# A change to a kernel

A Trainium2 kernel in Tile. Each change is traced through the code before it is run; then its result is given, and at the end why.

## The inputs

From the reference program:

~~~python
D_MODEL = 1024
BATCH = 1
SEQ = 512
DEPTH = 2
EXPAND = 2
D_INNER = EXPAND * D_MODEL
CHUNK = 128
NORM_EPS = 1e-6
S5_WIDTH = D_INNER // 2
S5_GROUP = 16
S5_GROUPS = S5_WIDTH // S5_GROUP
S5_STATE = 64
SSD_WIDTH = D_INNER - S5_WIDTH
SSD_HEAD_DIM = 64
SSD_HEADS = SSD_WIDTH // SSD_HEAD_DIM
SSD_GROUPS = 2
SSD_REP = SSD_HEADS // SSD_GROUPS
SSD_STATE = 128
SSD_CONV = 4
SSD_CONV_DIM = SSD_WIDTH + 2 * SSD_GROUPS * SSD_STATE
AB_PROJ = D_INNER + S5_WIDTH + SSD_CONV_DIM + SSD_HEADS
RET_HEADS = 4
RET_QK_DIM = D_MODEL // RET_HEADS
RET_V_DIM = D_INNER // RET_HEADS
RET_PROJ = 2 * RET_HEADS * RET_QK_DIM + 2 * D_INNER
ROPE_BASE = 10000.0
N_EVEN = (DEPTH + 1) // 2
N_ODD = DEPTH // 2
kernel_name = 's5_ssd_retention_hybrid'
F32 = jnp.float32
_first_inputs = setup_inputs
_narrow_inputs = setup_inputs
~~~

The reference program's inputs, by name, type and shape:

~~~text
x: float32 [1, 512, 1024]
layer_norm_w: float32 [2, 1024]
ab_w_in: float32 [1, 1024, 4624]
s5_lam_re: float32 [1, 64, 64]
s5_lam_im: float32 [1, 64, 64]
s5_log_dt: float32 [1, 64]
s5_b_re: float32 [1, 64, 64, 16]
s5_b_im: float32 [1, 64, 64, 16]
s5_c_re: float32 [1, 64, 16, 64]
s5_c_im: float32 [1, 64, 16, 64]
s5_d: float32 [1, 1024]
s5_glu_w: float32 [1, 1024, 1024]
s5_glu_b: float32 [1, 1024]
ssd_conv_w: float32 [1, 4, 1536]
ssd_conv_b: float32 [1, 1536]
ssd_dt_bias: float32 [1, 16]
ssd_a_log: float32 [1, 16]
ssd_d: float32 [1, 16]
ssd_norm_w: float32 [1, 1024]
ab_w_out: float32 [1, 2048, 1024]
ret_w_in: float32 [1, 1024, 6144]
ret_gn_w: float32 [1, 2048]
ret_gn_b: float32 [1, 2048]
ret_w_out: float32 [1, 2048, 1024]
final_norm_w: float32 [1024]
~~~

## The kernel

This version passes the check below. Parts that the changes do not touch are left out, as marked.

~~~python
import math
from contextlib import ExitStack, contextmanager
import numpy as np
import concourse.bass as bass
import concourse.tile as tile
from concourse import mybir
from concourse.masks import make_identity
from concourse._compat import with_exitstack
F32 = mybir.dt.float32
F32R = mybir.dt.float32r
I32 = mybir.dt.int32
AF = mybir.ActivationFunctionType
ALU = mybir.AluOpType
P = 128
SEQ = 512
D = 1024
KD = D // P
EPS = 1e-6
NC4 = SEQ // P
T5 = 8
NK = SEQ // T5
BUFS = {'x': 16, 'v': 17, 'm': 20, 's': 4, 'p': 5, 'f': 8}
POOL_P = ((1, 1), (2, 1), (3, 1))
WARM = 11
SPLIT = [f"z{m}" for m in range(16)] + [f"u{m}" for m in range(2, 8)]
SILU_Z = tuple(range(8, 16))
GELU_P = ()
AX, AZ = 200, 600
KEEP = (2, 3)
POOL_Z = (7,)
VEC_X = ((0, 0), (1, 0), (0, 1), (1, 1))
ORDER = """x8 x10 d0 x9 x11 q0 x0 x1 x2 x3 e0 b0 x4 x5 x6 x7 w0 a0 s0 u2 u3 k0 b1 s1 z0 z1 a1 c0 s2 z2 z3 u4 u5 k1 b2
 s3 z4 z5 a2 c1 z6 z7 n0 n1 u6 u7 k2 b3 a3 c2 o0 o1 z8 z9 z10 z11 k3 o2 o3 c3 z12 z13 z14 z15 o4 o5 p0 p1 p2 p3 o6 o7 p4 p5 p6 p7"""
MAGIC = 12582912.0
LOG2E = 1.4426950408889634
LN2_HI = 0.693359375
LN2_LO = -2.12194440e-4
TWO_PI_1 = 6.28125
TWO_PI_2 = 0.0019350051879882812
TWO_PI_3 = 2.0 * math.pi - 6.28125 - 0.0019350051879882812
@with_exitstack
def trunk_kernel(ctx: ExitStack, tc: tile.TileContext, a: dict, out: bass.AP):
    nc = tc.nc
    vec, act, pool, pe, sp = nc.vector, nc.scalar, nc.gpsimd, nc.tensor, nc.sync
    cp = ctx.enter_context(tc.tile_pool(name="cp", bufs=1))
    wq = ctx.enter_context(tc.tile_pool(name="wq", bufs=2))
    hp = ctx.enter_context(tc.tile_pool(name="hp", bufs=1))
    wp = ctx.enter_context(tc.tile_pool(name="wp", bufs=2))
    tp = ctx.enter_context(tc.tile_pool(name="tp", bufs=1))
    sv = ctx.enter_context(tc.tile_pool(name="sv", bufs=1))
    sm = ctx.enter_context(tc.tile_pool(name="sm", bufs=1))
    pp = ctx.enter_context(tc.tile_pool(name="pp", bufs=4, space=bass.MemoryType.PSUM))
    dp = ctx.enter_context(tc.tile_pool(name="dp", bufs=1, space=bass.MemoryType.DRAM))
    def acc(name):
        return pp.tile([P, 512], F32, name=name, tag="acc", bufs=3)
    def aux(name, tag="a"):
        return pp.tile([P, 512], F32, name=name, tag=tag, bufs=2 if tag == "a" else 3)
    def const(name, shape, src=None):
        t = cp.tile(shape, F32, name=name)
        if src is not None:
            sp.dma_start(t, src)
        return t
    wcount = [0]
    wdma = {}
    def after(name):
        return tc.issue_after(wdma[name])
    @contextmanager
    def rank(v):
        old = tc.cur_priority
        tc.cur_priority = v
        yield
        tc.cur_priority = old
    def rank_w():
        wcount[0] += 1
        return rank(-2000000 + 20 * wcount[0])
    def rank_e():
        return rank(-1000000 + 20 * wcount[0])
    def ld_w(src, name, halves=1, ahead=0):
        raw = wp.tile([P, KD, P], F32, name=name + "w", tag="raw", bufs=3)
        with rank(tc.cur_priority - ahead):
            wdma[name] = sp.dma_start(raw, src).ins
        return split_w(raw, name, halves)
    def split_w(raw, name, halves=1):
        h = wq.tile([P, KD, P], F32R, name=name + "h", tag="wh", bufs=2)
        lo = wq.tile([P, KD, P], F32R, name=name + "l", tag="wl", bufs=2)
        n = KD // halves
        with rank_w():
            for k in range(0, KD, n):
                act.activation(h[:, k:k + n], raw[:, k:k + n], AF.Copy)
                vec.tensor_tensor(lo[:, k:k + n], raw[:, k:k + n], h[:, k:k + n].bitcast(F32), op=ALU.subtract)
        return h, lo
    def mm3(ps, w, xh, xl, ks=range(KD), start=True, stop=True):
        wh, wl = w
        ks = list(ks)
        for i, k in enumerate(ks):
            pe.matmul(ps, wh[:, k, :], xh[k], start=start and i == 0, stop=False)
            pe.matmul(ps, wh[:, k, :], xl[k], start=False, stop=False)
            pe.matmul(ps, wl[:, k, :], xh[k], start=False, stop=stop and i == len(ks) - 1)
    def split(src, th, tl):
        act.activation(th, src, AF.Copy)
        vec.tensor_tensor(tl, src, th.bitcast(F32), op=ALU.subtract)
    lnw = const("lnw", [P, 2, KD])
    ident = cp.tile([P, P], F32, name="ident")
    make_identity(nc, ident)
    ones = cp.tile([P, 1], F32, name="ones")
    vec.memset(ones, 1.0)
    def rsqrt_col(parts, n, name):
        r = sm.tile([P, 8], F32, name=name, tag="rs_col", bufs=2)
# ... lines 109 to 113 left out
        vec.tensor_scalar(y.bitcast(I32), ms.bitcast(I32), 1, None, op0=ALU.logical_shift_right)
        vec.tensor_scalar(ms8, ms, -1.0 / 8192, None, op0=ALU.mult)
        vec.tensor_scalar(y.bitcast(I32), y.bitcast(I32), -1.0, 1597463007.0, op0=ALU.mult, op1=ALU.add)
        vec.scalar_tensor_tensor(t, y, y, ms, op0=ALU.mult, op1=ALU.mult)
        vec.scalar_tensor_tensor(u, t, -3.0, y, op0=ALU.add, op1=ALU.mult)
        vec.scalar_tensor_tensor(t, u, u, ms, op0=ALU.mult, op1=ALU.mult)
        vec.scalar_tensor_tensor(y, t, -12.0, u, op0=ALU.add, op1=ALU.mult)
        vec.scalar_tensor_tensor(t, y, y, ms8, op0=ALU.mult, op1=ALU.mult)
        vec.scalar_tensor_tensor(u, t, 768.0 / 8192, y, op0=ALU.add, op1=ALU.mult)
        return u
    def rsqrt_small(y, ss, n, name, w=4):
        ms = sm.tile([P, w], F32, name=name + "ms", tag="rs_ms", bufs=2, padded_shape=[P, 4])
        vec.tensor_scalar(ms, ss, 1.0 / n, EPS, op0=ALU.mult, op1=ALU.add)
        yi = sm.tile([P, w], I32, name=name + "yi", tag="rs_yi", bufs=2, padded_shape=[P, 4])
        vec.tensor_scalar(yi, ms.bitcast(I32), 1, None, op0=ALU.logical_shift_right)
        vec.tensor_scalar(yi, yi, -1.0, 1597463007.0, op0=ALU.mult, op1=ALU.add)
        cur = yi.bitcast(F32)
        for it in range(3):
            t = sm.tile([P, w], F32, name=f"{name}t{it}", tag="rs_t", bufs=2, padded_shape=[P, 4])
# ... lines 133 to 136 left out
    def rstd(sqs, n, name, bc):
        ps = aux(name + "ps")
        for c in range(NC4):
            for i, s in enumerate(sqs):
                pe.matmul(ps[:, c:c + 1], s[:, c * P:(c + 1) * P], ones,
                          start=i == 0, stop=i == len(sqs) - 1)
        y = sm.tile([P, 4], F32, name=name + "y", tag="rs_y", bufs=4)
        rsqrt_small(y, ps[:, 0:4], n, name)
        pb = aux(name + "pb")
        for c in range(NC4):
            pe.transpose(pb[:, c * P:(c + 1) * P], y[:, c:c + 1].broadcast_to([P, P]), ident)
        act.activation(bc, pb, AF.Copy)
        return y
    def t(tag, name, dt=F32, n=SEQ):
        return (hp if tag in ("x", "m") else tp).tile([P, n], dt, name=name, tag=tag, bufs=BUFS[tag], padded_shape=[P, SEQ + 4 if tag == "p" else SEQ])
    def f(name, shape, dt=F32):
        return tp.tile(shape, dt, name=name, tag="f", bufs=BUFS["f"])
    def big(name, shape):
        return tp.tile(shape, F32, name=name, tag="big", bufs=1)
    hT = []
    def layer0():
        sq = []
        xn = [t("v" if k == KD - 1 else "x", f"xn{k}") for k in range(KD)]
        xs = [t("m", f"x{k}") for k in range(KD)]
        xh, xl = [], []
        wr = [0]
        def ld_raw(src, name, ahead=0):
            tag = ("raw", "wh", "wl")[wr[0] % 3]
            wr[0] += 1
            raw = (wp if tag == "raw" else wq).tile([P, KD, P], F32, name=name + "w", tag=tag, bufs=3 if tag == "raw" else 2)
            wcount[0] += 1
            with rank(tc.cur_priority - ahead):
                wdma[name] = sp.dma_start(raw, src).ins
            return raw
        def mm1(ps, raw, x):
            for k in range(KD):
                pe.matmul(ps, raw[:, k, :], x[k], start=k == 0, stop=k == KD - 1)
        def proj(src, name, tag="acc", ahead=0):
            ps = acc(name) if tag == "acc" else aux(name, tag)
            if name in SPLIT:
                mm3(ps, ld_w(src, name, ahead=ahead), xh, xl)
            else:
                mm1(ps, ld_raw(src, name, ahead), xn)
            return ps
        warm = aux("warm", "b")
        with rank(-4000000):
            for i in range(WARM):
                pe.matmul(warm[:, 0:P], ones.broadcast_to([P, P]), ones.broadcast_to([P, P]), start=True, stop=True)
            act.activation(sv.tile([P, 1], F32, name="warm_act"), ones, AF.Copy)
        rbc = cp.tile([P, SEQ], F32, name="rbc0")
        with rank(-3000000):
            s5pr = t("m", "s5p", n=192).rearrange("p (i w) -> p i w", w=64)
            sp.dma_start(s5pr, a["s5p"])
            sp.dma_start(lnw, a["lnw"])
            w0 = []
            for k in range(KD):
                sp.dma_start(xs[k], a["xT"][k])
                if k == 0:
                    w0 += [ld_raw(a["w_u"][m], f"u{m}") for m in range(1)]
            w0 += [ld_raw(a["w_u"][m], f"u{m}") for m in range(1, 2)]
            for k in range(KD):
                q = t("p", f"xq{k}")
                act.activation(q, xs[k], AF.Square)
                act.activation(xs[k], xs[k], AF.Identity, scale=lnw[:, 0, k:k + 1])
                if k:
                    vec.tensor_tensor(sq[0], sq[0], q, op=ALU.add)
                sq.append(q)
            pu = [acc(f"u{m}") for m in range(2)]
            for k in range(KD):
                pe.matmul(pu[0], w0[0][:, k, :], xs[k], start=k == 0, stop=k == KD - 1)
            rstd(sq[:1], D, "rs0", rbc)
            mm1(pu[1], w0[1], xs)
            for k in range(KD):
                vec.tensor_tensor(xn[k], xs[k], rbc, op=ALU.mult)
        tri = const("tri", [P, P], a["tri"])
        hpar = const("hpar", [P, 2, 16], a["hpar"])
        cvw = const("cvw", [P, 12, 5], a["cvw"])
        chp = const("chp", [P, 4, KD], a["chp"])
        s5 = {}
        u_d = dp.tile([T5, D, NK], F32, name="u_d")
        def parts(_):
            for k in range(KD):
                h, lo = t("x", f"xh{k}", F32R), t("x", f"xl{k}", F32R)
                split(xn[k], h, lo)
                xh.append(h), xl.append(lo)
        def s5_in(m):
            ps = proj(a["w_u"][m], f"u{m}") if m > 1 else pu[m]
            with rank_e():
                us = t("p", f"us{m}")
                ud, sd = us.rearrange("p (t k) -> p t k", t=T5), ps.rearrange("p (k t) -> p t k", t=T5)
                if m > 1:
                    act.activation(ud, sd, AF.Copy)
                else:
                    vec.tensor_tensor(ud, sd, rbc.rearrange("p (k t) -> p t k", t=T5), op=ALU.mult)
                sp.dma_start(u_d[:, m * P:(m + 1) * P, :].rearrange("t c k -> c t k"),
                             us.rearrange("p (t k) -> p t k", t=T5))
        def s5_begin(_):
            s5.update(s5_params(s5pr))
            s5_setup(s5)
        s5_in(0)
        s5_in(1)
        sA = [P, NC4, 16]
        dtn = sv.tile(sA, F32, name="dtn")
        dda = sv.tile(sA, F32, name="dda")
        def steps(_):
            ps_dt = acc("dt")
            raw = wp.tile([P, KD, 16], F32, name="dtw", tag="raw", bufs=3, padded_shape=[P, KD, P])
            sp.dma_start(raw, a["w_dt"])
            for k in range(KD):
                pe.matmul(ps_dt[0:16], raw[:, k], xn[k], start=k == 0, stop=k == KD - 1)
            vT = t("s", "vT")[0:16]
            dtt = t("s", "dtt")[:, 0:384].rearrange("p (i c h) -> p i c h", i=6, c=NC4)
            with rank_e():
                act.activation(vT, ps_dt[0:16], AF.Copy)
            ps_v = aux("ps_v")
            for c in range(NC4):
                pe.transpose(ps_v[:, c * 16:(c + 1) * 16], vT[:, c * P:(c + 1) * P], ident[0:16, 0:16])
            v = dtt[:, 0]
            vec.tensor_tensor(v, ps_v[:, 0:64].rearrange("p (c i) -> p c i", c=NC4),
                              hpar[:, 0, :].unsqueeze(1).broadcast_to(sA), op=ALU.add)
            e = dtt[:, 1]
            vec.scalar_tensor_tensor(e, v, -1.0, v, op0=ALU.mult, op1=ALU.max)
            act.activation(e, e, AF.Exp, scale=-1.0)
            ea = sv.tile([P, 16], F32, name="ea")
# ... lines 261 to 273 left out
            vec.scalar_tensor_tensor(dtn, q, 2.0, v, op0=ALU.mult, op1=ALU.add)
            vec.scalar_tensor_tensor(dda, dtn, -1.0, ea.unsqueeze(1).broadcast_to(sA), op0=ALU.mult, op1=ALU.mult)
        nacs = sv.tile(sA, F32, name="nacs")
        dcd = sv.tile([P, 3, NC4, 16], F32, name="dcd")
        ds, cd, ec = dcd[:, 0], dcd[:, 1], dcd[:, 2]
        at_d = dp.tile([NC4, 16, P], F32, name="at_d")
        def decay(_):
            ps_a = aux("ps_a")
            pe.matmul(ps_a[:, 0:64], tri, dda.rearrange("p c h -> p (c h)"), start=True, stop=True)
            pe.matmul(ps_a[:, 64:128], ones.broadcast_to([P, P]), dda.rearrange("p c h -> p (c h)"), start=True, stop=True)
            vec.tensor_scalar(nacs.rearrange("p c h -> p (c h)"), ps_a[:, 0:64], -1.0, None, op0=ALU.mult)
            vec.tensor_tensor(ds.rearrange("p c h -> p (c h)"), ps_a[:, 64:128], nacs.rearrange("p c h -> p (c h)"), op=ALU.add)
            vec.tensor_copy(cd.rearrange("p c h -> p (c h)"), ps_a[:, 64:128])
            vec.tensor_copy(ec.rearrange("p c h -> p (c h)"), ps_a[:, 0:64])
            dcf = dcd.rearrange("p i c h -> p (i c h)")
            act.activation(dcf, dcf, AF.Exp)
            vec.tensor_tensor(ds, ds, dtn, op=ALU.mult)
            ps_at = aux("ps_at")
            for c in range(NC4):
                pe.matmul(ps_at[0:16, c * P:(c + 1) * P], dda[:, c, :], tri, start=True, stop=True)
            aT = t("s", "aT")[0:16].rearrange("p (c l) -> p c l", c=NC4)
            vec.tensor_copy(aT.rearrange("p c l -> p (c l)"), ps_at[0:16])
            sp.dma_start(at_d.rearrange("c h l -> h c l"), aT)
        xbc = [None] * 12
        def conv(m):
            ps = proj(a["w_xbc"][m], f"xbc{m}", ahead=AX)
            g = t("v", f"cva{m}")
            with rank_e():
                act.activation(g, ps, AF.Identity, scale=cvw[:, m, 3:4], bias=cvw[:, m, 4:5])
                for j in range(2, -1, -1):
                    d = 3 - j
                    vec.scalar_tensor_tensor(g[:, d:], ps[:, 0:SEQ - d], cvw[:, m, j:j + 1], g[:, d:],
                                             op0=ALU.mult, op1=ALU.add)
            act.activation(g, g, AF.Silu)
            xbc[m] = g
        prev = [None, None]
        def ssd(c):
            yb, bT, cT = xbc[0:8], xbc[8:10], xbc[10:12]
            cs = slice(c * P, (c + 1) * P)
            ps_cb = aux(f"cb{c}", "b")
            for gr in range(2):
                pe.matmul(ps_cb[:, gr * P:(gr + 1) * P], bT[gr][:, cs], cT[gr][:, cs], start=True, stop=True)
            cbn = t("s", f"cbn{c}").rearrange("p (i g l) -> p i g l", i=2, g=2)
            cbm, bn = cbn[:, 0], cbn[:, 1]
            vec.tensor_tensor(cbm, ps_cb[:, 0:256].rearrange("p (g l) -> p g l", g=2),
                              tri.unsqueeze(1).broadcast_to([P, 2, P]), op=ALU.mult)
            if c < NC4 - 1:
                ps_b = aux(f"pb{c}", "b")
                for gr in range(2):
                    pe.transpose(ps_b[:, gr * P:(gr + 1) * P], bT[gr][:, cs], ident)
                act.activation(bn.rearrange("p g l -> p (g l)"), ps_b[:, 0:256], AF.Copy)
            for gr in range(2):
                hs = slice(8 * gr, 8 * gr + 8)
                xdt = t("v", f"xdt{c}{gr}").rearrange("p (h d) -> p h d", d=64)
                ps_x = aux(f"px{c}{gr}", "b")
                for i in range(4):
                    pe.transpose(ps_x[:, i * P:(i + 1) * P], xbc[4 * gr + i][:, cs], ident)
                vec.tensor_tensor(xdt, ps_x.rearrange("p (h d) -> p h d", d=64),
                                  dtn[:, c, hs].unsqueeze(2).broadcast_to([P, 8, 64]), op=ALU.mult)
                if c < NC4 - 1:
                    xds = t("v", f"xds{c}{gr}")
                    vec.tensor_tensor(xds.rearrange("p (h d) -> p h d", d=64), ps_x.rearrange("p (h d) -> p h d", d=64),
                                      ds[:, c, hs].unsqueeze(2).broadcast_to([P, 8, 64]), op=ALU.mult)
                    ps_s = aux(f"st{c}{gr}", "b")
                    pe.matmul(ps_s, bn[:, gr, :], xds, start=True, stop=True)
                if c > 0:
                    ps_o = aux(f"yo{c}{gr}", "b")
                    pe.matmul(ps_o, cT[gr][:, cs], prev[gr], start=True, stop=True)
                    yo = t("v", f"yos{c}{gr}")
                    vec.tensor_tensor(yo.rearrange("p (h d) -> p h d", d=64), ps_o.rearrange("p (h d) -> p h d", d=64),
                                      ec[:, c, hs].unsqueeze(2).broadcast_to([P, 8, 64]), op=ALU.mult)
                dec = tp.tile([P, 8, P], F32, name=f"dec{c}{gr}", tag="g", bufs=3)
                sp.dma_start(dec, at_d[c, hs, :].partition_broadcast(P))
                for i in range(8):
                    act.activation(dec[:, i, :], dec[:, i, :], AF.Abs, bias=nacs[:, c, 8 * gr + i:8 * gr + i + 1])
                act.activation(dec, dec, AF.Exp, scale=-1.0)
                vec.tensor_tensor(dec, dec, cbm[:, gr, :].unsqueeze(1).broadcast_to([P, 8, P]), op=ALU.mult)
                ps_y = aux(f"y{c}{gr}", "b")
                for pr in range(4):
                    if c > 0:
                        pe.matmul(ps_y[:, pr * P:(pr + 1) * P], yo[:, pr * P:(pr + 1) * P], ident, start=True, stop=False)
                    for hh in range(2):
                        i = 2 * pr + hh
                        pe.matmul(ps_y[64 * hh:64 * hh + 64, pr * P:(pr + 1) * P], xdt[:, i, :], dec[:, i, :],
                                  start=c == 0, stop=True)
                for pr in range(4):
                    m = 4 * gr + pr
                    vec.scalar_tensor_tensor(yb[m][:, cs], xbc[m][:, cs], chp[:, 0, m:m + 1],
                                             ps_y[:, pr * P:(pr + 1) * P], op0=ALU.mult, op1=ALU.add)
                if c == 0:
                    prev[gr] = t("s", f"prev{gr}")
                    act.activation(prev[gr], ps_s, AF.Copy)
                elif c < NC4 - 1:
                    h_ = prev[gr].rearrange("p (h d) -> p h d", d=64)
                    vec.tensor_tensor(h_, h_, cd[:, c, hs].unsqueeze(2).broadcast_to([P, 8, 64]), op=ALU.mult)
                    vec.tensor_tensor(prev[gr], prev[gr], ps_s, op=ALU.add)
        z_d = dp.tile([16, P, SEQ], F32, name="z_d")
        def gate_in(m):
            ps = proj(a["w_za" if m >= 8 else "w_zb"][m % 8], f"z{m}", ahead=AZ)
            with rank_e():
                zt = t("p", f"z{m}s")
                act.activation(zt, ps, AF.Silu if m in SILU_Z else AF.Copy)
                sp.dma_start(z_d[m], zt)
        y5h, y5l, za = [None] * 8, [None] * 8, [None] * 8
        ybh, ybl = [None] * 8, [None] * 8
        def glu_in(m):
            if za[m - m % 2] is None:
                zp = f(f"za{m}r", [P, 2, SEQ])
                za[m - m % 2:m - m % 2 + 2] = [zp[:, 0], zp[:, 1]]
            zt = za[m]
            sp.dma_start(zt, z_d[8 + m])
            y = s5["y"].get(m)
            if y is None:
                y = t("m", f"y5{m}r")
                sp.dma_start(y, s5["y_d"][m])
            h, lo = t("m", f"y5h{m}", F32R), t("m", f"y5l{m}", F32R)
            if 8 + m not in SILU_Z:
                act.activation(zt, zt, AF.Silu)
            if m // 2 in GELU_P:
                act.activation(y, y, AF.Gelu_apprx_tanh)
            (pool if m in POOL_Z else vec).tensor_tensor(zt, zt, y, op=ALU.mult)
            split(y, h, lo)
            y5h[m], y5l[m] = h, lo
        def ssd_norm(gr):
            yb = xbc[0:8]
            sqs = []
            for i in range(4):
                m = 4 * gr + i
                zt = t("p", f"zb{m}r")
                sp.dma_start(zt, z_d[m])
                if m not in SILU_Z:
                    act.activation(zt, zt, AF.Silu)
                pool.tensor_tensor(yb[m], yb[m], zt, op=ALU.mult)
                act.activation(zt, yb[m], AF.Square)
                if i:
                    pool.tensor_tensor(sqs[0], sqs[0], zt, op=ALU.add)
                sqs.append(zt)
            rg = t("m", f"rg{gr}")
            rstd(sqs[:1], 512, f"rsg{gr}", rg)
            for i in range(4):
                m = 4 * gr + i
                vec.scalar_tensor_tensor(yb[m], yb[m], chp[:, 1, m:m + 1], rg, op0=ALU.mult, op1=ALU.mult)
                h, lo = t("v", f"ybh{m}", F32R), t("s" if m == 7 else "v", f"ybl{m}", F32R)
                split(yb[m], h, lo)
                ybh[m], ybl[m] = h, lo
        h_d = dp.tile([KD, P, SEQ], F32, name="h_d")
        def out_b(m):
            ps = acc(f"ob{m}")
            mm3(ps, ld_w(a["w_o0"][m, 1], f"ob{m}"), ybh, ybl)
            with rank_e():
                x = t("p", f"hb{m}")
                with after(f"ob{m}"):
                    sp.dma_start(x, a["xT"][m])
                vec.tensor_tensor(x, ps, x, op=ALU.add)
                sp.dma_start(h_d[m], x)
        stage = dict(a=lambda j: s5_state(s5, u_d, j), b=lambda j: s5_kern(s5, j), c=lambda j: s5_out(s5, j),
                     k=lambda j: s5_taps(s5, j), d=steps, e=decay, q=s5_begin, w=parts, u=s5_in,
                     s=ssd, x=conv, z=gate_in, p=glu_in, n=ssd_norm, o=out_b)
        for o in ORDER.split():
            stage[o[0]](int(o[1:]))
        yah, yal = [], []
        for m in range(8):
            ps = acc(f"gl{m}")
            mm3(ps, ld_w(a["w_glu"][m], f"gl{m}"), y5h, y5l)
            with rank_e():
                sg = t("p", f"sg{m}")
                act.activation(sg, ps, AF.Sigmoid, bias=chp[:, 3, m:m + 1])
                vec.tensor_tensor(sg, sg, za[m], op=ALU.mult)
                h, lo = t("x", f"yah{m}", F32R), t("x", f"yal{m}", F32R)
                split(sg, h, lo)
            yah.append(h), yal.append(lo)
        for m in range(KD):
            ps = acc(f"oa{m}")
            mm3(ps, ld_w(a["w_o0"][m, 0], f"oa{m}"), yah, yal)
            with rank_e():
# ... lines 449 to 453 left out
                vec.tensor_tensor(x, ps, x, op=ALU.add)
                hT.append(x)
    def cmul(eng, o, x, y, shape, name, conj_tmp):
        (orr, oi), (xr, xi), (yr, yi) = o, x, y
        t1, t2 = conj_tmp
        eng.tensor_tensor(t1, xr, yr, op=ALU.mult)
        eng.tensor_tensor(t2, xi, yi, op=ALU.mult)
        eng.tensor_tensor(orr, t1, t2, op=ALU.subtract)
        eng.tensor_tensor(t1, xr, yi, op=ALU.mult)
        eng.tensor_tensor(t2, xi, yr, op=ALU.mult)
        eng.tensor_tensor(oi, t1, t2, op=ALU.add)
    def s5_params(pr):
        W = 64
# ... lines 467 to 469 left out
        def s():
            cnt[0] += 1
            return scr[(cnt[0] - 1) // 8][:, (cnt[0] - 1) % 8]
# ... lines 473 to 491 left out
        vec.tensor_tensor(dt, em, sf, op=ALU.add)
# ... lines 493 to 496 left out
        vec.tensor_tensor(xa, lr, dt, op=ALU.mult)
        sf, em = exp_parts(xa)
        mag = s()
        vec.tensor_tensor(mag, em, sf, op=ALU.add)
# ... lines 501 to 503 left out
        vec.tensor_tensor(th, li, dt, op=ALU.mult)
        n = s()
        vec.tensor_scalar(n, th, 0.5 / math.pi, MAGIC, op0=ALU.mult, op1=ALU.add)
        vec.tensor_scalar(n, n, MAGIC, None, op0=ALU.subtract)
# ... lines 508 to 514 left out
        vec.tensor_tensor(zz, hh, hh, op=ALU.mult)
# ... lines 516 to 520 left out
        vec.scalar_tensor_tensor(qq, qq, 1.0, hh, op0=ALU.add, op1=ALU.mult)
# ... lines 522 to 528 left out
        vec.tensor_tensor(nr, cm_, mag, op=ALU.mult)
        vec.tensor_tensor(nr, nr, em1, op=ALU.add)
        vec.tensor_scalar(pw[:, 0, 0, :], nr, 1.0, None, op0=ALU.add)
        den, t1, t2 = s(), s(), s()
        vec.tensor_tensor(den, lr, lr, op=ALU.mult)
        vec.tensor_tensor(t1, li, li, op=ALU.mult)
        vec.tensor_tensor(den, den, t1, op=ALU.add)
# ... lines 536 to 539 left out
        vec.tensor_tensor(t1, nr, lr, op=ALU.mult)
        vec.tensor_tensor(t2, ai, li, op=ALU.mult)
        vec.tensor_tensor(t1, t1, t2, op=ALU.subtract)
        vec.tensor_tensor(cf[:, 0, :], t1, den, op=ALU.mult)
        vec.tensor_tensor(t1, ai, lr, op=ALU.mult)
        vec.tensor_tensor(t2, nr, li, op=ALU.mult)
        vec.tensor_tensor(t1, t1, t2, op=ALU.add)
# ... lines 547 to 556 left out
        al = f("s5al", [P, 8, 2, 32])
# ... lines 558 to 562 left out
        pws = sv.tile([P, 2, 8, 2, 32], F32, name="s5pws")
        pool.memset(pws[:, :, 0, 0, :], 1.0)
        pool.memset(pws[:, :, 0, 1, :], 0.0)
        for par in range(2):
# ... lines 567 to 570 left out
        al_d = dp.tile([8, 2, 64, 2, 32], F32, name="al_d")
# ... lines 572 to 574 left out
        m8 = sv.tile([P, 32], F32, name="s5m8")
        vec.tensor_tensor(m8, mag[:, 0:32], mag[:, 0:32], op=ALU.mult)
        for _ in range(2):
            vec.tensor_tensor(m8, m8, m8, op=ALU.mult)
        rot = big("rot", [P, 2, 32, NK])
        pool.memset(rot[:, 0, :, 0:1], 1.0)
        pool.memset(rot[:, 1, :, 0:1], 0.0)
        h32 = [P, 32]
        scr4 = scr4[:, 0:192].rearrange("p (i w) -> p i w", w=32)
# ... lines 584 to 586 left out
        def square():
            vec.tensor_tensor(w1, ca, ca, op=ALU.mult)
            vec.tensor_tensor(w2, sa, sa, op=ALU.mult)
            vec.scalar_tensor_tensor(sb_, ca, 2.0, sa, op0=ALU.mult, op1=ALU.mult)
            vec.tensor_tensor(cb_, w1, w2, op=ALU.subtract)
            vec.tensor_tensor(w1, cb_, cb_, op=ALU.mult)
            vec.tensor_tensor(w2, sb_, sb_, op=ALU.mult)
            vec.tensor_tensor(w1, w1, w2, op=ALU.add)
            vec.tensor_scalar(w1, w1, -0.5, 1.5, op0=ALU.mult, op1=ALU.add)
            vec.tensor_tensor(ca, cb_, w1, op=ALU.mult)
            vec.tensor_tensor(sa, sb_, w1, op=ALU.mult)
# ... lines 598 to 602 left out
        while n < NK:
            lv = lvs[:, n.bit_length() - 1]
            vec.tensor_copy(lv[:, 0], ca)
            vec.tensor_copy(lv[:, 1], sa)
            for k0 in range(0, n, 16):
                nn = min(16, n - k0)
                sh = [P, 32, nn]
                cc, cs_ = (lv[:, i].unsqueeze(2).broadcast_to(sh) for i in range(2))
                xr, xi = (rot[:, i, :, k0:k0 + nn] for i in range(2))
                yr, yi = (rot[:, i, :, n + k0:n + k0 + nn] for i in range(2))
                cmul(pool, (yr, yi), (xr, xi), (cc, cs_), sh, "rot", (rt[:, 0, :, 0:nn], rt[:, 1, :, 0:nn]))
            n *= 2
            if n < NK:
                square()
        return dict(pws=pws, al_d=al_d, cf=cf, m8=m8, rot=rot)
    def s5_setup(s5):
        kd = dp.tile([4, P, 2, 256], F32, name="kd")
        zt = f("s5z", [P, 2, P])
        pool.memset(zt, 0.0)
        for j in range(4):
            sp.dma_start(kd[j, :, :, 0:P], zt)
        cf = s5["cf"]
        sH = [P, 16, 16]
        bAh, bd = [], []
        for ci in range(2):
            x = t("m", f"s5bA{ci}").rearrange("p (g c) -> p g c", c=16)
            sp.dma_start(x, a["s5bA"][:, ci])
            bAh.append(x)
        cm = t("m", "s5cm").rearrange("p (i g c) -> p i g c", i=2, c=16)
        for gh in range(2):
            gl = slice(16 * gh, 16 * gh + 16)
            c0 = cf[:, 0, gl].unsqueeze(2).broadcast_to(sH)
            c1 = cf[:, 1, gl].unsqueeze(2).broadcast_to(sH)
            d = [t("m", f"s5bd{gh}{par}").rearrange("p (g c) -> p g c", c=32) for par in range(2)]
            for par in range(2):
                pool.memset(d[par][:, :, 16 - 16 * par:32 - 16 * par], 0.0)
            for ci in range(2):
                pool.tensor_tensor(cm[:, 0], c0, bAh[ci][:, gl], op=ALU.mult)
                pool.tensor_tensor(cm[:, 1], c1, bAh[1 - ci][:, gl], op=ALU.mult)
                for par in range(2):
                    q = slice(64 * par, 64 * par + 64)
                    pool.tensor_tensor(d[par][64 * ci:64 * ci + 64, :, 16 * par:16 * par + 16], cm[q, ci], cm[q, 1 - ci],
                                       op=ALU.subtract if ci else ALU.add)
            bd.append(d)
        y_d = dp.tile([8, P, SEQ], F32, name="y_d")
        o_d = dp.tile([4, 4, P, SEQ], F32, name="o_d")
        eye, dK = const("eye", [P, 16], a["eye"]), const("dK", [P, 8], a["dK"])
        s5.update(eye=eye, dK=dK, kd=kd, bd=bd, y_d=y_d, o_d=o_d, X={}, U={}, y={}, os={})
    def s5_state(s5, u_d, j):
        rot = s5["rot"]
        U = f(f"U{j}", [P, 16, NK])
        for tt in range(T5):
            sp.dma_start(U[16 * tt:16 * tt + 16],
                         u_d[tt, 256 * j:256 * j + 256, :].rearrange("(g c) k -> c g k", c=16))
        pss = [aux(f"S{j}{c}") for c in range(2)]
        for par in range(2):
            g0 = 16 * j + 8 * par
            al, b, tm = (f(f"{n}{j}{par}", [P, 2, 8, 2, 32]) for n in ("al", "b", "tm"))
            for tt in range(T5):
                src = s5["al_d"][T5 - 1 - tt, :, g0:g0 + 8].rearrange("c g h f -> c (g h f)")
                sp.dma_start(al[16 * tt:16 * tt + 16].rearrange("p c g h f -> p c (g h f)"),
                             src.partition_broadcast(16))
            sp.dma_start(b, a["s5bP"][j, par])
            eng = pool if (j, par) in POOL_P else vec
            for c in range(2):
                eng.tensor_tensor(tm[:, c], al[:, c], b[:, c], op=ALU.mult)
            eng.tensor_tensor(tm[:, 0], tm[:, 0], tm[:, 1], op=ALU.add)
            for c in range(2):
                eng.tensor_tensor(al[:, c], al[:, c], b[:, 1 - c], op=ALU.mult)
            eng.tensor_tensor(al[:, 1], al[:, 1], al[:, 0], op=ALU.subtract)
            for c, Pt in enumerate((tm[:, 0], al[:, 1])):
                for i in range(8):
                    pe.matmul(pss[c][64 * par:64 * par + 64, i * NK:(i + 1) * NK],
                              Pt[:, i].rearrange("p h f -> p (h f)"), U[:, 8 * par + i, :],
                              start=True, stop=True)
        g8 = slice(8 * j, 8 * j + 8)
        mg = t("m", f"mg{j}").rearrange("p (g k) -> p g k", k=NK)
        act.activation(mg, s5["m8"][:, g8].unsqueeze(2).broadcast_to([P, 8, NK]), AF.Copy)
        vec.memset(mg[:, :, 0:1], 0.0)
        gi, gt = ([t("m", f"{n}{j}{c}").rearrange("p (g k) -> p g k", k=NK) for c in range(2)]
                  for n in ("gi", "X"))
        for c in range(2):
            sc = pss[c].rearrange("p (g k) -> p g k", k=NK)[:, :, 0:NK - 1]
            vec.memset(gi[c][:, :, 0:1], 0.0)
            vec.tensor_tensor(gi[c][:, :, 1:], sc, rot[:, 0, g8, 1:], op=ALU.mult)
            vec.tensor_tensor(gt[1 - c][:, :, 1:], sc, rot[:, 1, g8, 1:], op=ALU.mult)
        for c, op in enumerate((ALU.add, ALU.subtract)):
            vec.tensor_tensor(gi[c][:, :, 1:], gi[c][:, :, 1:], gt[c][:, :, 1:], op=op)
        for c in range(2):
            vec.tensor_tensor_scan(gt[c].rearrange("p g k -> p (g k)"), mg.rearrange("p g k -> p (g k)"),
                                   gi[c].rearrange("p g k -> p (g k)"), 0.0, op0=ALU.mult, op1=ALU.add)
        for c in range(2):
            vec.tensor_tensor(gi[c], gt[1 - c], rot[:, 1, g8], op=ALU.mult)
        for c in range(2):
            vec.tensor_tensor(gt[c], gt[c], rot[:, 0, g8], op=ALU.mult)
        X = (gt[0], mg)
        for par, c in ((0, 0), (1, 0), (0, 1), (1, 1)):
            q = slice(64 * par, 64 * par + 64)
            eng = vec if (par, c) in VEC_X else pool
            eng.tensor_tensor(X[par][64 * c:64 * c + 64], gt[c][q], gi[c][q], op=ALU.add if c else ALU.subtract)
        s5["X"][j], s5["U"][j] = X, U
    def s5_kern(s5, j):
        pws, kd, bd = (s5[k] for k in ("pws", "kd", "bd"))
        sh = [P, 4, T5, 16]
        s5["os"][j] = []
        o_d = s5["o_d"]
        ct = t("m", f"ct{j}").rearrange("p (i r g c) -> p i r g c", i=2, r=2, c=16)
        sp.dma_start(ct, a["s5c"][j])
        for hf in range(2):
            gs = slice(8 * j + 4 * hf, 8 * j + 4 * hf + 4)
            os = []
            for par in range(2):
                o, tm = t("m", f"O{j}{hf}{par}"), t("m", f"ot{j}{hf}{par}")
                for c, x in enumerate((o, tm)):
                    pool.tensor_tensor(x.rearrange("p (g k c) -> p g k c", g=4, c=16),
                                       ct[:, c, par, 4 * hf:4 * hf + 4].unsqueeze(2).broadcast_to(sh),
                                       pws[:, par, :, c, gs].rearrange("p k g -> p g k").unsqueeze(3).broadcast_to(sh),
                                       op=ALU.mult)
                pool.tensor_tensor(o, o, tm, op=ALU.add)
                sp.dma_start(o_d[j, 2 * hf + par], o)
                os.append(o.rearrange("p (g l) -> p g l", g=4))
            s5["os"][j].append(os)
    def s5_taps(s5, j):
        kd, bd = s5["kd"], s5["bd"]
        ps_k = aux(f"K{j}")
        for hf, os in enumerate(s5["os"][j]):
            for i in range(4):
                gp = 8 * j + 4 * hf + i
                for par in range(2):
                    pe.matmul(ps_k[32 * i:32 * i + 32, hf * P:(hf + 1) * P], bd[gp // 16][par][:, gp % 16, :],
                              os[par][:, i], start=par == 0, stop=par == 1)
        ks = t("m", f"ks{j}", n=2 * P).rearrange("p (g l) -> p g l", g=2)
        act.activation(ks.rearrange("p g l -> p (g l)"), ps_k[:, 0:256], AF.Copy)
        for hf in range(2):
            vec.scalar_tensor_tensor(ks[:, hf, 0:16], s5["eye"], s5["dK"][:, 2 * j + hf:2 * j + hf + 1],
                                     ks[:, hf, 0:16], op0=ALU.mult, op1=ALU.add)
        sp.dma_start(kd[j, :, :, P:], ks)
    def s5_out(s5, j):
        kd, y_d, X, U = s5["kd"], s5["y_d"], s5["X"][j], s5["U"][j]
        O = []
        for qt in range(4):
            o = t("m", f"Or{j}{qt}")
            sp.dma_start(o, s5["o_d"][j, qt])
            O.append(o.rearrange("p (g l) -> p g l", g=4))
        Tp = []
        for hf in range(2):
            x = f(f"T{j}{hf}", [P, 8, P])
            for tt in range(T5):
                src = kd[j, :, hf, P - 16 * tt:2 * P - 16 * tt].rearrange("(q c) l -> c q l", c=16)
                sp.dma_start(x[16 * tt:16 * tt + 16], src)
            Tp.append(x)
        ysb = [t("m", f"ysb{j}{th}").rearrange("p (t i c) -> p t i c", t=4, c=16) for th in range(2)]
        for hf in range(2):
            ps_y = aux(f"Y{j}{hf}")
            for i in range(4):
                for par in range(2):
                    q = slice(64 * par, 64 * par + 64)
                    dst = ps_y[q, i * P:(i + 1) * P]
                    pe.matmul(dst, X[par][:, 4 * hf + i, :], O[2 * hf + par][:, i], start=True, stop=False)
                    pe.matmul(dst, U[:, 8 * par + 4 * hf + i, :], Tp[hf][:, 2 * i + par, :],
                              start=False, stop=True)
            for th in range(2):
                act.activation(ysb[th][:, :, 4 * hf:4 * hf + 4, :],
                               ps_y.rearrange("p (i t c) -> p t i c", i=4, t=T5)[:, 4 * th:4 * th + 4], AF.Copy)
        y = [t("m", f"y5{j}{par}") for par in range(2)]
        for th in range(2):
            ps_t = aux(f"Yt{j}{th}")
            for i in range(4):
                pe.transpose(ps_t[:, i * P:(i + 1) * P], ysb[th][:, i].rearrange("p i c -> p (i c)"), ident)
            for par in range(2):
                act.activation(y[par].rearrange("p (k t) -> p t k", t=T5)[:, 4 * th:4 * th + 4, :],
                               ps_t.rearrange("p (t r k) -> p t r k", t=4, r=2)[:, :, par, :],
                               AF.Copy if j in GELU_P else AF.Gelu_apprx_tanh)
        for par in range(2):
            if j in KEEP:
                s5["y"][2 * j + par] = y[par]
            else:
                sp.dma_start(y_d[2 * j + par], y[par])
    def layer1():
# ... lines 782 to 787 left out
        hh, hl, sq = [], [], []
# ... lines 789 to 798 left out
        rnat = cp.tile([P, 4], F32, name="rnat")
        y_ = rstd(sq[:1], D, "rs1", rbc)
        vec.tensor_copy(rnat, y_)
        vec.tensor_tensor(cosT, cosT, rbc, op=ALU.mult)
        vec.tensor_tensor(sinT, sinT, rbc, op=ALU.mult)
        def proj(src, name, tag="acc"):
            ps = acc(name) if tag == "acc" else aux(name, tag)
            mm3(ps, ld_w(src, name), hh, hl)
            return ps
        def rot(h, which):
            pe_, po_ = (proj(a["w_qk"][h, which, i], f"qk{h}{which}{i}", "b" if h == 0 and which else "acc")
                        for i in range(2))
# ... lines 811 to 820 left out
            return r
        def mmx(ps, x, y, xs, ys, start, stop):
            if ys.stop - ys.start > P:
                prs = ((x[0], y[0]), (x[0], y[1]), (x[1], y[0]))
            else:
                prs = ((x[2], y[2]),)
            for i, (p, q) in enumerate(prs):
                pe.matmul(ps, p[:, xs], q[:, ys], start=start and i == 0, stop=stop and i == len(prs) - 1)
        def qkv(h):
# ... lines 830 to 843 left out
            for c in range(NC4):
                x = t("v", f"v{h}{c}s")
                mu = sm.tile([P, 1], F32, name=f"mu{h}{c}", tag="mu", bufs=4)
# ... lines 847 to 903 left out
        o0 = qkv(0)
        o1 = qkv(1)
        g0 = gate(0, o0)
        g1 = gate(1, o1)
# ... lines 908 to 913 left out
        o2 = qkv(2)
        o3 = qkv(3)
# ... lines 916 to 923 left out
        g2 = gate(2, o2)
# ... lines 925 to 927 left out
        g3 = gate(3, o3)
        yh, yl = g2[0] + g3[0], g2[1] + g3[1]
        ss = sv.tile([P, NC4, 4], F32, name="ss")
        def fold(c, i, ps, cols, part):
            x = fin[c][i][:, cols]
            vec.tensor_tensor(x, x, ps, op=ALU.add)
            sq = t("p", f"fq{c}{part}")
            act.activation(sq[:, cols], x, AF.Square, accum_out=ss[:, c, part:part + 1])
# ... lines 936 to 950 left out
        for kq in range(4):
            raw = wp.tile([P, 2, 512], F32, name=f"om{kq}w", tag="raw", bufs=3)
# ... lines 953 to 976 left out
def _tiles(w, kt, mt):
    k, m = w.shape
    return np.ascontiguousarray(w.reshape(kt, P, mt, P).transpose(2, 1, 0, 3))
def _layout(i):
# ... lines 981 to 987 left out
    r["w_u"] = _tiles(w[:, 2048:3072], KD, 8)
# ... lines 989 to 997 left out
    par = np.stack([x(i["s5_lam_re"])[0], x(i["s5_lam_im"])[0],
                    np.broadcast_to(x(i["s5_log_dt"])[0][:, None], (64, 64))])
# ... lines 1000 to 1009 left out
    r["eye"] = np.tile(np.eye(16, dtype=np.float32), (8, 1))
# ... lines 1011 to 1026 left out
    dec = np.stack([np.where(dd >= 0, (1.0 - 2.0 ** (-5.0 - h)) ** np.maximum(dd, 0) / 16.0, 0.0)
                          for h in range(4)])
    r["tab"] = np.concatenate([np.cos(th)[None], np.sin(th)[None], dec]).transpose(1, 0, 2)
    return {k: np.ascontiguousarray(v, dtype=np.float32) for k, v in r.items()}
def _build(arrays):
    import concourse.bacc as bacc
    nc = bacc.Bacc("TRN2", target_bir_lowering=False, num_devices=1, dynamic_dma_scratch_size=1024)
    aps = {k: nc.dram_tensor(f"in_{k}_dram", v.shape, F32, kind="ExternalInput").ap() for k, v in arrays.items()}
    out = nc.dram_tensor("out_0_dram", (SEQ, D), F32, kind="ExternalOutput").ap()
    with tile.TileContext(nc, schedule_with_timeline_sim=True) as tc:
        trunk_kernel(tc, aps, out)
    return nc
def kernel(**inputs):
    from concourse.bass_utils import run_bass_kernel_spmd
    arrays = _layout(inputs)
    nc = _build(arrays)
    r = run_bass_kernel_spmd(nc, [{f"in_{k}_dram": v for k, v in arrays.items()}], core_ids=[0])
    return r.results[0]["out_0_dram"].reshape(1, SEQ, D)
~~~

## The check

Each version is built for the chip and then run in the instruction-level simulator with its race detector on. The run must end, and the outputs must be finite and agree with the reference within bounds. A version can fail by a data race, a semaphore race, a deadlock, NaN or inf, wrong values, a read of memory that it has not written, or a refusal by the build. The simulator fills memory that was never written with NaN and refuses most reads of bytes that still belong to an earlier tile. Tile gives a tile its slot at its first write; tiles of one tag take their slots in the order in which the code first writes them, while other ready work may be reordered; a deadlock over slots is found when the kernel is built. The race detector takes semaphore waits and drains, with what follows from them, as order. Queue order serves between TensorE's matmuls and transposes, except in the row-tile case below; on another engine it does not order a compute instruction's write after an earlier compute instruction's read, whatever the distance. It also counts as data races, when nothing orders them, two engines on one PSUM bank and 32-partition quadrant, reads included; two matmuls from different row tiles of one tiling mode into one bank and quadrant; and two Pool instructions in which different Q7 cores both read or both write the same 16 partitions, the cores being counted from each operand's start partition. A wait on an engine's compute instruction covers its earlier compute instructions. Most reads of SBUF or PSUM bytes last written under another tensor's name are refused, padding included.

## Change 1, to the kernel above

~~~diff
--- before.py
+++ after.py
@@ -22,15 +22,16 @@
 BUFS = {'x': 16, 'v': 17, 'm': 20, 's': 4, 'p': 5, 'f': 8}
 POOL_P = ((1, 1), (2, 1), (3, 1))
 WARM = 11
-SPLIT = [f"z{m}" for m in range(16)] + [f"u{m}" for m in range(2, 8)]
+SPLIT = [f"z{m}" for m in range(16)] + [f"u{m}" for m in range(3, 8)]
 SILU_Z = tuple(range(8, 16))
 GELU_P = ()
 AX, AZ = 200, 600
 KEEP = (2, 3)
 POOL_Z = (7,)
 VEC_X = ((0, 0), (1, 0), (0, 1), (1, 1))
-ORDER = """x8 x10 d0 x9 x11 q0 x0 x1 x2 x3 e0 b0 x4 x5 x6 x7 w0 a0 s0 u2 u3 k0 b1 s1 z0 z1 a1 c0 s2 z2 z3 u4 u5 k1 b2
- s3 z4 z5 a2 c1 z6 z7 n0 n1 u6 u7 k2 b3 a3 c2 o0 o1 z8 z9 z10 z11 k3 o2 o3 c3 z12 z13 z14 z15 o4 o5 p0 p1 p2 p3 o6 o7 p4 p5 p6 p7"""
+ORDER = """x8 x10 d0 x9 x11 q0 x0 b0 x1 x2 l0 g0 x3 e0 x4 k0 x5 b1 x6 a0 x7 w0 g1 s0 u3 l1 t0 s1 z0 a1 k1 b2 z1 t1 s2 u4 c0 u5
+ t2 l2 g2 s3 z2 a2 k2 b3 z3 t3 u6 c1 u7 z4 l3 g3 z5 n0 z6 a3 z7 c2 n1 z8 k3 r0 z9 z10 r1 c3 z11 o0 p0 p1 o1 z12 p2 z13 p3 o2 z14
+ p4 p5 z15 o3 p6 p7 o4 o5 o6 o7"""
 MAGIC = 12582912.0
 LOG2E = 1.4426950408889634
 LN2_HI = 0.693359375
@@ -193,7 +194,7 @@
                 sp.dma_start(xs[k], a["xT"][k])
                 if k == 0:
                     w0 += [ld_raw(a["w_u"][m], f"u{m}") for m in range(1)]
-            w0 += [ld_raw(a["w_u"][m], f"u{m}") for m in range(1, 2)]
+            w0 += [ld_raw(a["w_u"][m], f"u{m}") for m in range(1, 3)]
             for k in range(KD):
                 q = t("p", f"xq{k}")
                 act.activation(q, xs[k], AF.Square)
@@ -201,11 +202,12 @@
                 if k:
                     vec.tensor_tensor(sq[0], sq[0], q, op=ALU.add)
                 sq.append(q)
-            pu = [acc(f"u{m}") for m in range(2)]
+            pu = [acc(f"u{m}") if m < 2 else aux(f"u{m}", "b") for m in range(3)]
             for k in range(KD):
                 pe.matmul(pu[0], w0[0][:, k, :], xs[k], start=k == 0, stop=k == KD - 1)
             rstd(sq[:1], D, "rs0", rbc)
             mm1(pu[1], w0[1], xs)
+            mm1(pu[2], w0[2], xs)
             for k in range(KD):
                 vec.tensor_tensor(xn[k], xs[k], rbc, op=ALU.mult)
         tri = const("tri", [P, P], a["tri"])
@@ -220,11 +222,11 @@
                 split(xn[k], h, lo)
                 xh.append(h), xl.append(lo)
         def s5_in(m):
-            ps = proj(a["w_u"][m], f"u{m}") if m > 1 else pu[m]
+            ps = proj(a["w_u"][m], f"u{m}") if m > 2 else pu[m]
             with rank_e():
                 us = t("p", f"us{m}")
                 ud, sd = us.rearrange("p (t k) -> p t k", t=T5), ps.rearrange("p (k t) -> p t k", t=T5)
-                if m > 1:
+                if m > 2:
                     act.activation(ud, sd, AF.Copy)
                 else:
                     vec.tensor_tensor(ud, sd, rbc.rearrange("p (k t) -> p t k", t=T5), op=ALU.mult)
@@ -233,8 +235,8 @@
         def s5_begin(_):
             s5.update(s5_params(s5pr))
             s5_setup(s5)
-        s5_in(0)
-        s5_in(1)
+        for m in range(3):
+            s5_in(m)
         sA = [P, NC4, 16]
         dtn = sv.tile(sA, F32, name="dtn")
         dda = sv.tile(sA, F32, name="dda")
@@ -307,6 +309,7 @@
             act.activation(g, g, AF.Silu)
             xbc[m] = g
         prev = [None, None]
+        held = {}
         def ssd(c):
             yb, bT, cT = xbc[0:8], xbc[8:10], xbc[10:12]
             cs = slice(c * P, (c + 1) * P)
@@ -348,6 +351,18 @@
                     act.activation(dec[:, i, :], dec[:, i, :], AF.Abs, bias=nacs[:, c, 8 * gr + i:8 * gr + i + 1])
                 act.activation(dec, dec, AF.Exp, scale=-1.0)
                 vec.tensor_tensor(dec, dec, cbm[:, gr, :].unsqueeze(1).broadcast_to([P, 8, P]), op=ALU.mult)
+                held[c, gr] = xdt, dec, yo if c > 0 else None
+                if c == 0:
+                    prev[gr] = t("s", f"prev{gr}")
+                    act.activation(prev[gr], ps_s, AF.Copy)
+                elif c < NC4 - 1:
+                    h_ = prev[gr].rearrange("p (h d) -> p h d", d=64)
+                    vec.tensor_tensor(h_, h_, cd[:, c, hs].unsqueeze(2).broadcast_to([P, 8, 64]), op=ALU.mult)
+                    vec.tensor_tensor(prev[gr], prev[gr], ps_s, op=ALU.add)
+        def ssd_y(c):
+            yb, cs = xbc[0:8], slice(c * P, (c + 1) * P)
+            for gr in range(2):
+                xdt, dec, yo = held[c, gr]
                 ps_y = aux(f"y{c}{gr}", "b")
                 for pr in range(4):
                     if c > 0:
@@ -360,13 +375,6 @@
                     m = 4 * gr + pr
                     vec.scalar_tensor_tensor(yb[m][:, cs], xbc[m][:, cs], chp[:, 0, m:m + 1],
                                              ps_y[:, pr * P:(pr + 1) * P], op0=ALU.mult, op1=ALU.add)
-                if c == 0:
-                    prev[gr] = t("s", f"prev{gr}")
-                    act.activation(prev[gr], ps_s, AF.Copy)
-                elif c < NC4 - 1:
-                    h_ = prev[gr].rearrange("p (h d) -> p h d", d=64)
-                    vec.tensor_tensor(h_, h_, cd[:, c, hs].unsqueeze(2).broadcast_to([P, 8, 64]), op=ALU.mult)
-                    vec.tensor_tensor(prev[gr], prev[gr], ps_s, op=ALU.add)
         z_d = dp.tile([16, P, SEQ], F32, name="z_d")
         def gate_in(m):
             ps = proj(a["w_za" if m >= 8 else "w_zb"][m % 8], f"z{m}", ahead=AZ)
@@ -408,6 +416,9 @@
                 if i:
                     pool.tensor_tensor(sqs[0], sqs[0], zt, op=ALU.add)
                 sqs.append(zt)
+            held["sq", gr] = sqs
+        def ssd_parts(gr):
+            yb, sqs = xbc[0:8], held["sq", gr]
             rg = t("m", f"rg{gr}")
             rstd(sqs[:1], 512, f"rsg{gr}", rg)
             for i in range(4):
@@ -426,7 +437,7 @@
                     sp.dma_start(x, a["xT"][m])
                 vec.tensor_tensor(x, ps, x, op=ALU.add)
                 sp.dma_start(h_d[m], x)
-        stage = dict(a=lambda j: s5_state(s5, u_d, j), b=lambda j: s5_kern(s5, j), c=lambda j: s5_out(s5, j),
+        stage = dict(l=lambda j: s5_load(s5, u_d, j), g=lambda j: s5_state(s5, j), a=lambda j: s5_scan(s5, j), t=ssd_y, r=ssd_parts, b=lambda j: s5_kern(s5, j), c=lambda j: s5_out(s5, j),
                      k=lambda j: s5_taps(s5, j), d=steps, e=decay, q=s5_begin, w=parts, u=s5_in,
                      s=ssd, x=conv, z=gate_in, p=glu_in, n=ssd_norm, o=out_b)
         for o in ORDER.split():
@@ -647,14 +658,15 @@
         y_d = dp.tile([8, P, SEQ], F32, name="y_d")
         o_d = dp.tile([4, 4, P, SEQ], F32, name="o_d")
         eye, dK = const("eye", [P, 16], a["eye"]), const("dK", [P, 8], a["dK"])
-        s5.update(eye=eye, dK=dK, kd=kd, bd=bd, y_d=y_d, o_d=o_d, X={}, U={}, y={}, os={})
-    def s5_state(s5, u_d, j):
-        rot = s5["rot"]
+        s5.update(eye=eye, dK=dK, kd=kd, bd=bd, y_d=y_d, o_d=o_d, X={}, U={}, y={}, os={}, P={})
+    def s5_load(s5, u_d, j):
         U = f(f"U{j}", [P, 16, NK])
         for tt in range(T5):
             sp.dma_start(U[16 * tt:16 * tt + 16],
                          u_d[tt, 256 * j:256 * j + 256, :].rearrange("(g c) k -> c g k", c=16))
-        pss = [aux(f"S{j}{c}") for c in range(2)]
+        s5["U"][j] = U
+    def s5_state(s5, j):
+        s5["P"][j] = []
         for par in range(2):
             g0 = 16 * j + 8 * par
             al, b, tm = (f(f"{n}{j}{par}", [P, 2, 8, 2, 32]) for n in ("al", "b", "tm"))
@@ -670,7 +682,12 @@
             for c in range(2):
                 eng.tensor_tensor(al[:, c], al[:, c], b[:, 1 - c], op=ALU.mult)
             eng.tensor_tensor(al[:, 1], al[:, 1], al[:, 0], op=ALU.subtract)
-            for c, Pt in enumerate((tm[:, 0], al[:, 1])):
+            s5["P"][j].append((tm[:, 0], al[:, 1]))
+    def s5_scan(s5, j):
+        rot, U = s5["rot"], s5["U"][j]
+        pss = [aux(f"S{j}{c}") for c in range(2)]
+        for par in range(2):
+            for c, Pt in enumerate(s5["P"][j][par]):
                 for i in range(8):
                     pe.matmul(pss[c][64 * par:64 * par + 64, i * NK:(i + 1) * NK],
                               Pt[:, i].rearrange("p h f -> p (h f)"), U[:, 8 * par + i, :],
@@ -700,7 +717,7 @@
             q = slice(64 * par, 64 * par + 64)
             eng = vec if (par, c) in VEC_X else pool
             eng.tensor_tensor(X[par][64 * c:64 * c + 64], gt[c][q], gi[c][q], op=ALU.add if c else ALU.subtract)
-        s5["X"][j], s5["U"][j] = X, U
+        s5["X"][j] = X
     def s5_kern(s5, j):
         pws, kd, bd = (s5[k] for k in ("pws", "kd", "bd"))
         sh = [P, 4, T5, 16]
~~~

### Trace

1. The hunks in order.
   - `SPLIT` loses u2, and `ORDER` is rewritten with stages l, g, t, r.
   - Prologue: `w0` gains u2 (third `ld_raw`, tag wl), `pu` gains a third bank in tag b, and `mm1(pu[2], w0[2], xs)` is added.
   - `s5_in`: thresholds go from 1 to 2, and it is called for m = 0..2.
   - `held` is added. `ssd` keeps xdt, dec, yo (tags v, g, v), and the `prev` update moves before the y matmuls. `ssd_y` does ps_y (tag b) and writes yb.
   - `ssd_norm` splits: squares stay (tag p), and `ssd_parts` does rstd, rg and ybh/ybl.
   - `s5_state` splits into `s5_load` (U), `s5_state` (al, b, tm) and `s5_scan` (S banks, mg, gi, X), with `s5["P"]` new.

2. Is u2 computed properly? `ld_raw` calls 0, 1, 2 take tags raw, wh, wl, all [P, KD, P] F32. `mm1(pu[2], w0[2], xs)` has start at k=0 and stop at k=7, on lnw-scaled xs. `s5_in(2)` takes the branch `vec.tensor_tensor(ud, sd, rbc...)`, which applies the norm factor as for u0 and u1. It has one PSUM input and one SBUF input, which is legal. `proj` is no longer called for u2, so nothing computes it twice. A plain fp32 product replaces a three-product split, so precision is not at stake.

3. Does `u_d` hold its rows before each load? l_j reads rows 256j..256j+255, which are u(2j) and u(2j+1). l0 needs u0, u1: prologue. l1 needs u2, u3: the order has `u3 l1`. l2 needs u4, u5: `u4 c0 u5 t2 l2`. l3 needs u6, u7: `u6 c1 u7 z4 l3`. All writers come first, and Tile tracks the DRAM tile.

4. Other producers before readers.
   - g1 precedes l1, but `s5_state` uses no U; a1 reads `s5["U"][1]` after l1.
   - c_j needs a_j, k_j, b_j: c0 follows a0 and k0; c1 follows a1 and k1; c2 follows a2 and k2; c3 follows a3 and k3.
   - e0 and x7 precede s0, and w0 precedes u3 and z0, so xh/xl are full.
   - n0 needs z0..z3 and t3: both are earlier. n1 needs z4..z7: `z7 c2 n1`.
   - p_m needs z(8+m): p0 after z8, p1 after z9, p4 and p5 after z13, p6 and p7 after z15.
   - o0 follows r1.

5. Do slots suffice? If, in code order, each tag's live tiles never exceed its slots, the earliest unfinished instruction always finds a slot, since tiles of one tag take slots in code order. The counts below use that.

6. Tag v, 17 slots; this is the tight one, since xdt and yo now live until t.
   - xn7 dies at w0, so xbc holds 12.
   - s0: 12 + xdt00 + xds00 = 14; xds00 dies at st; xdt01 + xds01 gives 15; end 14. t0 brings 12.
   - s1: gr 0 reaches 15, ends 14; gr 1 adds xdt11, xds11, yo11: at most 17 of 17. Ends 16.
   - t1 precedes s2, t2 precedes s3, so no two chunks overlap. s3 has no xds and reaches 16.
   - r: xbc8..11 are dead after s3. At m, 8-m originals plus 2(m+1) parts: m=6 gives 16; m=7 gives 17 less ybl7, which sits in tag s. It fits.

7. Tag g, 3 slots: dec(c,0) and dec(c,1) are held over, 2 live; t(c) frees both before s(c+1). Tag s, 4 slots: vT and dtt die in d0, aT in e0; then prev0, prev1 and cbn make 3. ybl7 comes after s3.

8. Tag f, 8 slots. l0, g0: U0 + 6 = 7, and after use of b00 and b01, 5. a0 precedes g1 and frees the four P tiles. g1 then l1: U0, 6, U1 = 8 at most. a1 leaves U0, U1; c0 adds T twice = 4, then U1. l2, g2: U1, U2 + 6 = 8 of 8. a2, c1 leave U2. l3, g3: U2, U3 + 6 = 8. a3, c2 leave U3; c3 adds 2; p takes 4 pairs. Never above 8.

9. Tag m, 20 slots. bd holds 4 until k1, then 2 until k3.
   - b0: 4 + ct + 4 O + ot = 10; k0 drops O; b1 again 10, then 8 remain.
   - a0 adds mg, gi×2, X×2: 13, leaving 10 (gt0 and mg are X). a1: 15, leaving 12; k1: 13, leaving 6. b2: 12, leaving 10.
   - c0: 10 + 4 Or + 2 ysb = 16; y is first written after Or and X0 are done, and even counted together it is 18 of 20. Leaves 8.
   - a2 13, leaving 10; k2, b3 12; c1 16; a3 13; c2 16, leaving bd 2, O3 4, X3 2, y4, y5 = 10. k3 then leaves 4; r and c3 are small.
   - p: 4 kept y at first, and p7 holds 16 parts + y7 = 17.

   The unseen parameter lines run in q0, still before any b or a, so their neighbours in this tag are as before.

10. Tag x, 16: w0 step k holds 7-k + 2(k+1): 15 at k=6, 16 at k=7. All uses of xn in x and d stages come before w0. Tag p, 5: sq0 of gr 0 and of gr 1 held across, plus one zt or z tile and the next: 3 or 4. us0..us2 pass through singly.

11. PSUM. acc: u0, u1 held, then released by `s5_in`. Tag b, 3: warm, u2; inside ssd st and yo live together after px is read; the `prev` update frees st before t. Tag a, 2: S0 and S1 together in a_j only, K and Y singly. Total 3 + 2 + 3 = 8 banks, unchanged.

12. Does moving the `prev` update change a value? `pe.matmul(ps_o, cT[gr][:, cs], prev[gr]...)` still precedes the update in code, and its result is in yo. `ssd_y` reads yo, not prev. For c=0 the expression `yo if c > 0 else None` never evaluates the unset name. `xdt` is stored as the (h d) view and indexed `xdt[:, i, :]`, as needed.

13. Is a chunk overwritten too soon? `ssd_y(c)` writes yb[m][:, cs], the columns that only s(c) transposes, and t(c) comes after s(c). s(c+1) reads other columns. n0 and n1 follow t3. ps_y is filled as before: the full-width yo product opens each column group, two 64-partition products close it, all with K = 128, so one row tile; each group's start clears only bits of groups already closed.

14. Pool neighbours. Shifted Pool operands (`cm[q]` into `d[par][64*ci...]`) occur only in `s5_setup`; the following Pool work is still b0, as before, because x and e stages hold no Pool instructions. With all four `VEC_X` pairs listed, the X halves run on VectorE. g and b stages on Pool use all 128 partitions from 0, so the same cores meet the same rows.

15. Names and space: `s5["P"]` is created in `s5_setup` before g0; `held["sq", gr]` is set by n before r; stage keys l, g, t, r are new and unique. No tile tag grows in size or count. Lines of `steps` and the parameter code are partly unseen and unchanged.

16. Weighing: no fault was found. The riskiest access is the hold of xdt, dec and yo from s(c) to t(c), with v at 17 of 17 in s1; it is closed by `t0 s1` in `ORDER`, which frees chunk 0's tiles first. The next is f at 8 of 8 in g1, g2 and g3, closed by a_j and c_j standing before the next g. The forecast is that the version passes.

Verdict before the run: it passes the check (chance of passing: 87 in 100).

### Result

The version passed the check. It also gave the right result on a Trainium2 chip.

## Why change 1 passed

A near version produced NaN or inf:

~~~text
NonfiniteError: u_d_240 has 8192 nan elements, 50%
~~~

From that version to this one:

~~~diff
--- before.py
+++ after.py
@@ -30,6 +30,6 @@
 POOL_Z = (7,)
 VEC_X = ((0, 0), (1, 0), (0, 1), (1, 1))
-ORDER = """x8 x10 d0 x9 x11 q0 x0 b0 x1 x2 g0 x3 e0 x4 k0 x5 b1 x6 a0 x7 w0 g1 s0 u3 t0 s1 z0 a1 k1 b2 z1 t1 s2 u4 c0 u5
- t2 g2 s3 z2 a2 k2 b3 z3 t3 u6 c1 u7 z4 g3 z5 n0 z6 a3 z7 c2 n1 z8 k3 r0 z9 z10 r1 c3 z11 o0 p0 p1 o1 z12 p2 z13 p3 o2 z14
+ORDER = """x8 x10 d0 x9 x11 q0 x0 b0 x1 x2 l0 g0 x3 e0 x4 k0 x5 b1 x6 a0 x7 w0 g1 s0 u3 l1 t0 s1 z0 a1 k1 b2 z1 t1 s2 u4 c0 u5
+ t2 l2 g2 s3 z2 a2 k2 b3 z3 t3 u6 c1 u7 z4 l3 g3 z5 n0 z6 a3 z7 c2 n1 z8 k3 r0 z9 z10 r1 c3 z11 o0 p0 p1 o1 z12 p2 z13 p3 o2 z14
  p4 p5 z15 o3 p6 p7 o4 o5 o6 o7"""
 MAGIC = 12582912.0
@@ -438,5 +438,5 @@
                 vec.tensor_tensor(x, ps, x, op=ALU.add)
                 sp.dma_start(h_d[m], x)
-        stage = dict(g=lambda j: s5_state(s5, u_d, j), a=lambda j: s5_scan(s5, j), t=ssd_y, r=ssd_parts, b=lambda j: s5_kern(s5, j), c=lambda j: s5_out(s5, j),
+        stage = dict(l=lambda j: s5_load(s5, u_d, j), g=lambda j: s5_state(s5, j), a=lambda j: s5_scan(s5, j), t=ssd_y, r=ssd_parts, b=lambda j: s5_kern(s5, j), c=lambda j: s5_out(s5, j),
                      k=lambda j: s5_taps(s5, j), d=steps, e=decay, q=s5_begin, w=parts, u=s5_in,
                      s=ssd, x=conv, z=gate_in, p=glu_in, n=ssd_norm, o=out_b)
@@ -660,10 +660,12 @@
         eye, dK = const("eye", [P, 16], a["eye"]), const("dK", [P, 8], a["dK"])
         s5.update(eye=eye, dK=dK, kd=kd, bd=bd, y_d=y_d, o_d=o_d, X={}, U={}, y={}, os={}, P={})
-    def s5_state(s5, u_d, j):
+    def s5_load(s5, u_d, j):
         U = f(f"U{j}", [P, 16, NK])
         for tt in range(T5):
             sp.dma_start(U[16 * tt:16 * tt + 16],
                          u_d[tt, 256 * j:256 * j + 256, :].rearrange("(g c) k -> c g k", c=16))
-        s5["U"][j], s5["P"][j] = U, []
+        s5["U"][j] = U
+    def s5_state(s5, j):
+        s5["P"][j] = []
         for par in range(2):
             g0 = 16 * j + 8 * par
~~~

The place that could most easily break is the moved read of `u_d`. `g1` now runs before `u3`, and `s5_in(3)` is the only writer of `u_d` rows 384 to 511. Each transfer for j=1 reads `u_d[tt, 256 * j:256 * j + 256, :]`, rows 256 to 511.

What keeps it right is the separate stage `s5_load`, placed after the writer in `ORDER`: `g1 s0 u3 l1`. `s5_state` reads only `al_d` and `s5bP`. The first use of U1 is in `a1`, later still.

In the near version `s5_state` itself loads U, and its order is `w0 g1 s0 u3`. At `g1`, rows 256 to 383 are written, since u2 moved into the prologue, but rows 384 to 511 are not. One transfer covers 256 × 64 = 16384 elements, and the unwritten 128 × 64 = 8192 are half. That is exactly "u_d_240 has 8192 nan elements, 50%". In that order `g0`, `g2` and `g3` already stand after their u stages, so only j=1 fails.

The deciding rule comes from the check's statement and the message: never-written memory is NaN. Tile orders a read only after writes that the code has already issued; it cannot wait for a later one.

The trace in hindsight. Step 3 decided it, with "l1 needs u2, u3: the order has `u3 l1`", and step 4 adds that g1 uses no U.

Step 8, "= 8 at most" for g1 then l1, and step 16, "f at 8 of 8 in g1": counted in code order as step 5 sets it, the peak there is 6, since b10 is dead before al11 is first written and U1 follows once b11 is dead too; g2 and g3, with two U tiles, reach 7. Steps 6 and 16, v at 17 in s1: the peak is 16, since each xds is dead before its yo is first written, and gr 0 reaches 14, not 15. Step 16, "a_j and c_j standing before the next g": `c0` follows `g1` and `c1` follows `g2`; a_j and c_(j-1) come first. Step 13, "opens each column group", holds only for c > 0; at c=0 each half has its own start.

The claim in step 14 that shifted Pool operands are only in `s5_setup` rests partly on left-out lines. The pass settles the doubts over slots in v, f and m.

To carry over. When a stage is moved earlier in a hand-written order, list every DRAM range it reads and check that each stage writing part of that range is issued before it; split off the load if only the rest may move.
